# A change to a kernel

A Trainium2 kernel in raw Bass. Each change is traced through the code before it is run; then its result is given, and at the end why.

## The inputs

From the reference program:

~~~python
D_MODEL = 1024
BATCH = 1
SEQ = 256
DEPTH = 1
N_MIXERS = 4
HEAD_DIM = 64
N_Q_HEADS = D_MODEL // HEAD_DIM
N_KV_HEADS = 4
GQA_GROUP = N_Q_HEADS // N_KV_HEADS
ATTN_Q_DIM = N_Q_HEADS * HEAD_DIM
ATTN_KV_DIM = N_KV_HEADS * HEAD_DIM
ATTN_IN_DIM = ATTN_Q_DIM + 2 * ATTN_KV_DIM
SWA_WINDOW = 128
SWA_BLOCK = 128
MOBA_BLOCK = 256
MOBA_TOP_K = 3
MOBA_Q_CHUNK = 64
GLA_HEADS = 4
GLA_KEY_DIM = D_MODEL // (2 * GLA_HEADS)
GLA_VAL_DIM = D_MODEL // GLA_HEADS
GLA_GATE_RANK = 16
GLA_GATE_TEMP = 16.0
GLA_IN_DIM = 2 * GLA_HEADS * GLA_KEY_DIM + 2 * GLA_HEADS * GLA_VAL_DIM + GLA_GATE_RANK
HGRN_EXPAND = 128
HGRN_HEADS = D_MODEL // HGRN_EXPAND
HGRN_KEY_DIM = HGRN_EXPAND
HGRN_VAL_DIM = D_MODEL // HGRN_HEADS
HGRN_IN_DIM = 4 * D_MODEL
LIN_CHUNK = 64
D_FF = ((8 * D_MODEL + 3 * 256 - 1) // (3 * 256)) * 256
RMS_EPS = 1e-6
DEPTH_2 = 2
N_EVEN = (DEPTH_2 + 1) // 2
N_ODD = DEPTH_2 // 2
A_WIDTH = D_MODEL // 2
A_HEADS = 4
A_HEAD_DIM = A_WIDTH // A_HEADS
C_NOPE = 64
def setup_inputs(seed=0):
    out = dict(first_inputs(seed))
    for name, value in second_inputs(seed + 1).items():
        if name != "x":
            out[name + "_2"] = value
    return out
def setup_inputs(seed=0):
    import zlib
    import numpy as np
    out = dict(_drawn_inputs(seed))
    spreads = {}
    factors = {'norm_mix': 3.932,
     'norm_ffn': 3.049,
     'ab_norm_2': 3.131,
     'ab_head_g_2': 8.0,
     'ab_v_g_2': 6.694,
     'ab_bs_2': 6.406,
     'c_norm_2': 8.0,
     'c_q_g_2': 8.0,
     'c_kv_g_2': 8.0,
     'ffn_norm_2': 2.67,
     'final_norm_2': 2.84}
    for name, (base, spread) in spreads.items():
        noise = np.random.default_rng([zlib.crc32(name.encode()), seed]).standard_normal(out[name].shape)
        drawn = base * np.exp(spread * noise) if base else spread * noise
        out[name] = __import__('jax').numpy.asarray(drawn.astype(out[name].dtype))
    for name, factor in factors.items():
        out[name] = (out[name] * factor).astype(out[name].dtype)
    return out
~~~

## The kernel

This version passes the check below. Parts that the changes do not touch are left out, as marked.

~~~python
import math
from contextlib import ExitStack
import concourse.bass as bass
from concourse import mybir
F32 = mybir.dt.float32
F32R = mybir.dt.float32r
I32 = mybir.dt.int32
ALU = mybir.AluOpType
ACT = mybir.ActivationFunctionType
AX = mybir.AxisListType.X
P = 128
SEQ = 256
NT = SEQ // P
DM = 1024
KT = DM // P
# ... lines 16 to 21 left out
CW = 256
N1 = FF1 // CW
N2 = FF2 // CW
# ... lines 25 to 37 left out
SLOTS = 4
SLOT = 2048
class Chunk:
    def __init__(self, index, slot, use, prev, shape):
        self.index, self.slot, self.use, self.prev, self.shape = index, slot, use, prev, shape
def weight_schedule():
# ... lines 44 to 48 left out
    def add(phase, shape, slot=None):
# ... lines 50 to 57 left out
    for _ in range(6):
        add("swa_in", (KT, CW))
    for _ in range(4):
        add("swa_out", (2, DM))
    up, spare, gate, down = [cycle[(at[0] + i) % SLOTS] for i in range(SLOTS)]
    add("ffn1", (KT, CW), up)
    add("ffn1", (KT, CW), spare)
    for _ in range(N1 - 2):
        add("ffn1", (KT, CW), gate)
        add("ffn1", (2, DM), down)
        add("ffn1", (KT, CW), up)
    add("ffn1", (KT, CW), gate)
    add("ffn1", (KT, CW), up)
    add("ffn1", (2, DM), down)
    add("ffn1", (2, DM), spare)
    cycle[:] = gate, up, spare, down
    at[0] = 0
    for i in range(13):
        if i == 3:
            at[0] += 1
        add("ab_in", (KT // 2, 2 * CW) if i < 4 else (KT, 16 if i == 4 else CW))
    for _ in range(4):
        add("ab_out", (2, DM))
    def squared_relu(phase):
        add(phase, (KT, CW))
        add(phase, (KT, CW))
        for _ in range(N2 - 2):
            add(phase, (2, DM))
            add(phase, (KT, CW))
# ... lines 87 to 89 left out
    for n in (KVL + CR, KVL + CR, QL, QL):
        add("c_in", (KT // 2, n))
# ... lines 92 to 99 left out
def build(nc, t_in, out):
# ... lines 101 to 103 left out
    with ctx:
        def sb(name, shape, dt=F32):
            return ctx.enter_context(nc.sbuf_tensor(name, shape, dt))
        w_raw = [sb(f"w_raw{s}", [P, SLOT]) for s in range(SLOTS)]
        w_hi = [sb(f"w_hi{s}", [P, SLOT], F32R) for s in range(SLOTS)]
        w_lo = [sb(f"w_lo{s}", [P, SLOT], F32R) for s in range(SLOTS)]
        def view(ring, ch):
            k, n = ch.shape
# ... lines 112 to 119 stand in the diff
        ident = sb("ident", [P, P])
        swap = sb("swap", [P, P])
        sel = sb("sel", [AH, AH, P])
        wsT = sb("wsT", [P, BG, P])
        bs_all = sb("bs_all", [P, BG, P])
        dist = sb("dist", [P, SWA_COLS])
        gain_cols = sb("gain_cols", [P, KT])
        ARENA = 13700
        arena = sb("arena", [P, ARENA])
        ssq = sb("ssq", [P, NT, 2])
        mean_sq = sb("mean_sq", [P, NT])
        rstd = sb("rstd", [P, NT])
        var = sb("var", [P, NT])
        rsq = sb("rsq", [P, NT])
        minus_half = sb("minus_half", [P, 16])
        one = sb("one", [AH, 1])
        sinks = sb("sinks", [P, NQH])
        pcols = sb("pcols", [P, 48])
        gate_b = sb("gate_b", [16, 1])
        pos_i = sb("pos_i", [P, NT], I32)
        pos_f = sb("pos_f", [P, NT])
        freq = sb("freq", [P, HALF])
        ang = sb("ang", [P, NT, HALF])
        turns = sb("turns", [P, NT, HALF])
        cosr = sb("cosr", [P, NT, HALF])
        cos = sb("cos", [P, NT, HALF])
        sin = sb("sin", [P, NT, HALF])
        used = [0]
        def take(parts, *shape):
            n = math.prod(shape)
            a = arena[0:parts, used[0]:used[0] + n]
            used[0] += n
            assert used[0] <= ARENA, used[0]
            if len(shape) == 1:
                return a
            names = "abcd"[:len(shape)]
            return a.rearrange(f"p ({' '.join(names)}) -> p {' '.join(names)}",
                               **{names[i]: shape[i] for i in range(len(shape))})
# ... lines 158 to 163 stand in the diff
        swa_v = take(P, NT, NKV * HD)
        swa_s = take(P, 3, 4, SWA_COLS + 2)
        SWA_PARTS = ((0, 1 + P), (1 + P, 2 + SWA_COLS))
        swa_pT = take(P, 2, 12, P)
        x_cols = swa_pT.rearrange("p a b c -> p (a b c)")[:, 0:KT * SEQ].rearrange("p (k t c) -> p k t c", k=KT, t=NT)
# ... lines 169 to 206 left out
        uT_hi = w_hi[plain_slot][:].rearrange("p (t k c) -> p t k c", t=NT, k=KT)
        uT_lo = w_lo[plain_slot][:].rearrange("p (t k c) -> p t k c", t=NT, k=KT)
# ... lines 209 to 249 left out
        psum = ctx.enter_context(nc.psum_tensor("bank", [P, 8, 512], F32))
        bank = [psum[:, i] for i in range(8)]
        S = {n: ctx.enter_context(nc.semaphore(n)) for n in (
            "hi_done lo_done mm_done acc_done head_loaded head3_loaded head4_loaded xq0_loaded xq1_loaded xq2_loaded xq3_loaded head_hi head_lo x0_loaded x1_loaded sinks_loaded small_loaded ws_loaded pos_loaded "
            "gain_loaded cgain_loaded consts_ready dist_step "
            "resid_ready ssq_ready rstd_ready xn_ready t_psum xTh_ready xTl_ready "
            "rope_angle rope_ready "
# ... lines 257 to 263 stand in the diff
            "qk_padded conv_begun conv_ready qk_ready v1_ready u_ready vb_ready sig_ready "
            "vb_sumsq vb_rstd vn_ready sp_psum sp_read nM_psum e_exp e_ready st_psum w_ready num_psum num_ready "
            "h_sumsq h_rstd hn_ready hT_psum ab_full ab_hi ab_lo pads_ready "
# ... lines 267 to 296 left out
        V_TILE = (5, 3)
        HALF_D = (slice(0, DM // 2), slice(DM // 2, DM))
        def half_turn(n, t, j):
# ... lines 300 to 305 stand in the diff
            return t, k, bank[LAT_BANK[i]][:, 0:(k.stop - k.start) * P].rearrange("p (k c) -> p k c", c=P)
        def mixed(ch, e, cols):
            return view(w_raw, ch).rearrange("p k (h e) -> p k h e", e=e)[:, :, :, cols]
# ... lines 309 to 332 left out
        def _(sp):
# ... lines 334 to 343 left out
            def load(ch, src, it=0, stride=0):
                if ch.prev is not None:
                    sp.wait_ge(S["lo_done"], ch.prev + 1 + it * stride)
                sp.dma_start(view(w_raw, ch), src).then_inc(loaded[ch.slot], 16)
# ... lines 348 to 355 left out
            for q, done in enumerate((S["head_loaded"], S["head1_loaded"], S["head2_loaded"], loaded[head[0].slot])):
                k = slice(2 * q, 2 * q + 2)
                sp.dma_start(x_cols[:, k], t_in["x_quarters"][q]).then_inc(S[f"xq{q}_loaded"], 16)
                if q:
                    sp.dma_start(view(w_raw, head[0])[:, k], w[5][:, k]).then_inc(done, 16)
            for half, done in enumerate((S["head3_loaded"], loaded[head[1].slot])):
                k = slice(4 * half, 4 * half + 4)
                sp.dma_start(view(w_raw, head[1])[:, k], w[4][:, k]).then_inc(done, 16)
            for t, done in enumerate((S["head4_loaded"], loaded[head[2].slot])):
                sp.dma_start(x_res[:, t], t_in["x"][0, t * P:(t + 1) * P]).then_inc(S[("x0_loaded", "x1_loaded")[t]], 16)
                k = slice(4 * t, 4 * t + 4)
                sp.dma_start(view(w_raw, head[2])[:, k], w[0][:, k]).then_inc(done, 16)
# ... lines 368 to 377 left out
            load(c[1], gu[:, :, N1])
# ... lines 379 to 433 left out
        def _(pool):
# ... lines 435 to 499 left out
            pool.wait_ge(S["mm_done"], sched["ab_in"][3].index + 1)
# ... lines 501 to 545 left out
        def _(act):
# ... lines 547 to 552 left out
            act.dma_start(view(w_raw, sched["swa_in"][0])[:, 0:2], t_in["swa_w_in_blocks"][5][:, 0:2]).then_inc(S["head_loaded"], 16)
            split = [0]
            def high(ch, it=0, stride=0):
                act.wait_ge(loaded[ch.slot], 16 * (ch.use + 1) + it * (16 if stride else 0))
                if ch.prev is not None:
                    act.wait_ge(S["mm_done"], ch.prev + 1 + it * stride)
                act.activation(view(w_hi, ch), view(w_raw, ch), ACT.Copy).then_inc(S["hi_done"], 1)
            def high_half(ch, half):
                if half == 0:
                    act.wait_ge(loaded[ch.slot], 16 * (ch.use + 1))
                    act.wait_ge(S["mm_done"], ch.prev + 1)
                ins = act.activation(view(w_hi, ch)[:, half], view(w_raw, ch)[:, half], ACT.Copy)
# ... lines 565 to 570 left out
            def sum_squares(n, t, js=(0, 1)):
                for j in js:
                    if n == 0:
                        act.wait_ge(S[("x0_loaded", "x1_loaded")[t]], 16)
                    elif n == 3:
                        act.wait_ge(S["xn_ready"], xn_turn(2, t, j))
                        act.activation(squares[:, t, HALF_D[j]], x_res[:, t, HALF_D[j]], ACT.Square, scale=DM ** -0.5,
# ... lines 578 to 583 left out
                    aside = (ab_junk if n == 2 else squares if n in UNSCALED else x_norm)[:, t, HALF_D[j]]
                    act.activation(aside, x_res[:, t, HALF_D[j]], ACT.Square, scale=DM ** -0.5,
                                   accum_out=ssq[:, t, j:j + 1]).then_inc(S["ssq_ready"], 1)
# ... lines 587 to 594 stand in the diff
                sum_squares(n, 1)
                transposed_high(use, 1)
                high_upto(then)
# ... lines 598 to 602 left out
            def head_x_high(q):
                act.wait_ge(S[f"xq{q}_loaded"], 16)
                for k in (2 * q, 2 * q + 1):
                    last = act.activation(xT_hi[:, :, k, :], x_cols[:, k], ACT.Copy, scale=gain_cols[:, k:k + 1])
                last.then_inc(S["xTh_ready"], 1)
            def head_high(ch, at, ready, done):
                act.wait_ge(ready, 16)
                act.activation(view(w_hi, ch)[:, at], view(w_raw, ch)[:, at], ACT.Copy).then_inc(done, 1)
            act.wait_ge(S["warm_ready"], 1)
            act.activation(cosr[:, 0, 0:NT], warm[:, 0:NT], ACT.Square)
# ... lines 613 to 624 left out
            act.wait_ge(S["mm_done"], c[0].index + 1)
            act.wait_ge(S["rstd_ready"], NT)
            for t in range(NT):
                last = act.activation(swa_v[:, t], bank[V_TILE[t]][:, 0:CW], ACT.Copy, scale=rstd[:, t:t + 1])
# ... lines 629 to 639 left out
            def swa_transposed(g, u):
# ... lines 641 to 643 left out
                act.activation(swa_pT[:, g % 2, 4 * u:4 * u + 4, :].rearrange("p a b -> p (a b)"),
                               bank[SWA_PT_BANK[g][u]][:], ACT.Copy).then_inc(S["swa_pt_ready"], 1)
            def swa_operand(g):
                act.wait_ge(S["swa_o_psum"], g + 1)
                act.activation(xT_hi[:, :, 2 * g:2 * g + 2, :], bank[3][:].rearrange("p (k t c) -> p t k c", t=NT, k=2),
                               ACT.Copy).then_inc(S["swa_oh_ready"], 1)
# ... lines 650 to 679 left out
            c = sched["ffn1"]
            enter(1, 1, c[3].index + 1)
            def silu_gate(ch, i, it=0):
# ... lines 683 to 688 stand in the diff
            def first_hidden_high(transposed, count, ready):
                act.wait_ge(S[transposed], count)
                act.activation(ff_hi[0][:], bank[2][:].rearrange("p (a b) -> p a b", a=2), ACT.Copy).then_inc(S[ready], 1)
            silu_gate(c[0], 0)
            high_upto(c[3].index + 1)
            first_hidden_high("ff1_t", 1, "ff1_hi")
            high_upto(c[4].index + 1)
            silu_gate(c[2], 1)
            high(c[5])
            high(c[6])
# ... lines 699 to 710 stand in the diff
                high(ch)
            silu_gate(c[-4], N1 - 1)
            split[0] = c[-1].index + 1
            high_upto(c[-1].index + 2)
            hidden_high(N1 - 1, buf=1)
            c = sched["ab_in"]
            def plain_high(t):
                for half in range(2):
                    act.wait_ge(S["t_psum"], 4 * (2 - 1) + 2 * t + half + 1)
                    act.activation(uT_hi[:, t, 4 * half:4 * half + 4, :].rearrange("p k c -> p (k c)"),
# ... lines 721 to 728 stand in the diff
                    act.activation(ab_v1[:, t, :, 0:AD], bank[4 + t][:].rearrange("p (a b) -> p a b", a=AH),
                                   ACT.Copy, scale=ab_rc[:, t:t + 1]).then_inc(S["v1_ready"], 1)
            def spatial_values():
                act.wait_ge(S["mm_done"], c[3].index + 1)
# ... lines 733 to 735 left out
            def token_factors():
                act.wait_ge(S["ab_rc_ready"], NT)
                for t in range(NT):
                    last = act.activation(ab_diag[:, t], ident[:], ACT.Copy, scale=ab_rc[:, t:t + 1])
# ... lines 740 to 759 left out
            act.wait_ge(S["mm_done"], c[4].index + 1)
# ... lines 761 to 765 left out
            for i in range(4):
                ch = c[5 + i]
                act.wait_ge(S["mm_done"], ch.index + 1)
                act.activation(ab_pad[:, 2 * i:2 * i + 2, 2:2 + SEQ], pairs(5 + i), ACT.Copy).then_inc(S["qk_padded"], 1)
                for f in range(2):
                    j = 8 * (CONV // 2) + 2 * i + f
                    last = act.activation(ab_cv[:, 2 * i + f], pairs(5 + i)[:, f], ACT.Copy, scale=pcols[:, j:j + 1])
# ... lines 773 to 778 left out
            def gating_u(i):
                ch = c[9 + i]
                act.wait_ge(S["mm_done"], ch.index + 1)
                act.activation(ab_u[:, 2 * i:2 * i + 2, :], pairs(9 + i), ACT.Gelu_apprx_tanh).then_inc(S["u_ready"], 1)
            def output_gate(i):
                ch = c[11 + i]
                act.wait_ge(S["mm_done"], ch.index + 1)
# ... lines 786 to 793 left out
            def numerators(h):
                for d in range(2):
                    act.wait_ge(S["num_psum"], 2 * h + d + 1)
                    act.activation(ab_num[:, d, h], bank[4 + d][:, 0:2 * (AD + 1)].rearrange("p (t v) -> p t v", t=NT),
                                   ACT.Copy).then_inc(S["num_ready"], 1)
            def full_high(j):
                act.wait_ge(S["ab_full"], j + 1)
                k = ab_slot[j]
                act.activation(xT_hi[:, :, k, :], ab_cv[:, j, :].rearrange("p (t c) -> p t c", t=NT),
                               ACT.Copy).then_inc(S["ab_hi"], 1)
            act.wait_ge(S["conv_ready"], 4)
            act.activation(ab_pad[:, :, 0:SEQ], ab_cv[:], ACT.Silu).then_inc(S["qk_ready"], 1)
# ... lines 806 to 832 left out
            def relu_square(f, ch, i, buf, it=0):
                act.wait_ge(S["mm_done"], ch.index + 1 + 4 * it)
                if not (f == 0 and i == 0):
                    act.wait_ge(S["ff2_lo"], N2 * f + i + 2 * it)
# ... lines 837 to 842 stand in the diff
                act.activation(ff_act[:], bank[0][:].rearrange("p (a b) -> p a b", a=2), ACT.Relu).then_inc(S["ff2_relu"], 1)
                first_hidden_high("ff2_t", f + 1, "ff2_hi")
                for t in range(NT):
                    sum_squares((4, 6)[f], t)
                high_upto(c[4].index + 1)
                relu_square(f, c[1], 1, 1)
                high_upto(c[5].index + 1)
                if f == 0:
                    act.wait_ge(S["rope_angle"], 1)
                    act.activation(sin[:], ang[:], ACT.Sin)
# ... lines 853 to 862 stand in the diff
                relu_square(f, c[-5], N2 - 2, 0)
                high_upto(c[-1].index + 2)
                relu_square(f, c[-3], N2 - 1, 1)
# ... lines 866 to 875 left out
            def latent_squares(i):
# ... lines 877 to 879 left out
                else:
                    act.wait_ge(S["mm_done"], sched["c_in"][(3, 1)[j]].index + 1)
# ... lines 882 to 884 left out
                act.activation(x_norm[:, t, a], bank[4 + 2 * t + 1 - j][:, 0:a.stop - a.start], ACT.Square,
                               scale=(QL, KVL)[j] ** -0.5, accum_out=c_ss[:, t, j:j + 1]).then_inc(S["c_ssq"], 1)
            def latent_high(i):
                act.wait_ge(S["c_t_psum"], i + 1)
                t, k, src = latent_psum(i)
                act.activation(xT_hi[:, t, k, :], src, ACT.Copy).then_inc(S["c_xh"], 1)
            def high_values(ch):
                act.wait_ge(loaded[ch.slot], 16 * (ch.use + 1))
                act.wait_ge(S["mm_done"], ch.prev + 1)
                act.activation(headed(value_part(w_hi, ch), CV), raw_values(ch), ACT.Copy).then_inc(S["c_vh"], 1)
            def high_keys(ch):
                act.activation(headed(nope_part(w_hi, ch), CN), raw_nope(ch), ACT.Copy).then_inc(S["hi_done"], 1)
                split[0] += 1
            def high_queries(ch):
                act.wait_ge(loaded[ch.slot], 16 * (ch.use + 1))
                act.wait_ge(S["mm_done"], ch.prev + 1)
                act.activation(headed(nope_part(w_hi, ch), CN), raw_nope(ch), ACT.Copy)
                act.activation(headed(rope_part(w_hi, ch), CR), raw_rope(ch), ACT.Copy).then_inc(S["hi_done"], 1)
                split[0] += 1
            def values(count, i, t):
                act.wait_ge(S["c_v_psum"], count)
                act.activation(c_v[:, t, i * 512:(i + 1) * 512], bank[V_BANK[i][t]][:], ACT.Copy).then_inc(S["c_v_ready"], 1)
            def query_tiles(n):
                act.wait_ge(S["c_qn_psum"], n + 1)
                act.activation(c_qn[:, 2 * n:2 * n + 2, :].rearrange("p a b -> p (a b)"), bank[QN_BANK[n]][:],
                               ACT.Copy, scale=-SCALE).then_inc(S["c_qn_ready"], 1)
            def rope_raw(j):
                act.wait_ge(S["mm_done"], sched["c_uq"][2 * j + 1].index + 1)
                act.activation(c_raw[:, j], bank[QR_BANK[j]][:], ACT.Copy).then_inc(S["c_raw_ready"], 1)
# ... lines 914 to 926 left out
            act.activation(c_cs.rearrange("p a b -> p (a b)"), bank[1][:], ACT.Copy, scale=-SCALE).then_inc(S["c_cs_ready"], 1)
# ... lines 928 to 940 left out
            act.activation(c_kr, bank[4][:, 0:SEQ], ACT.Copy).then_inc(S["c_krT_ready"], 1)
# ... lines 942 to 955 left out
            def denominators(n):
# ... lines 957 to 959 left out
                act.activation(c_R, bank[1][:], ACT.Copy).then_inc(S["c_R_ready"], 1)
            def output_high(n):
                act.wait_ge(S["c_of_ready"], n + 1)
                act.activation(xT_hi[:, :, 2 * n:2 * n + 2, :], features(c_of), ACT.Copy).then_inc(S["c_oh"], 1)
# ... lines 964 to 984 left out
        def _(dve):
# ... lines 986 to 992 left out
            def low(ch, it=0, stride=0):
                dve.wait_ge(S["hi_done"], ch.index + 1 + it * stride)
                dve.tensor_tensor(view(w_lo, ch), view(w_raw, ch), view(w_hi, ch).bitcast(F32),
                                  ALU.subtract).then_inc(S["lo_done"], 1)
            def low_half(ch, half):
                if half == 0:
                    dve.wait_ge(S["hi_done"], ch.index + 1)
                ins = dve.tensor_tensor(view(w_lo, ch)[:, half], view(w_raw, ch)[:, half],
                                        view(w_hi, ch)[:, half].bitcast(F32), ALU.subtract)
# ... lines 1002 to 1012 left out
                                             in1=gain[:, n % 2, d], op0=ALU.mult, op1=ALU.mult).then_inc(S["xn_ready"], 1)
            def transposed_low(n, t, halves=(0, 1)):
# ... lines 1015 to 1022 stand in the diff
                    d = HALF_D[j]
                    if (t, j) == (1, 1):
                        dve.wait_ge(S["mm_done"], sched[phase_of_norm[n]][-1].index + 1)
# ... lines 1026 to 1036 left out
            def enter(use, n, second, then):
                def part(half):
                    dve.wait_ge(S["hi_done"], second.index + 1)
                    k = slice(4 * half, 4 * half + 4)
                    return dve.tensor_tensor(view(w_lo, second)[:, k], view(w_raw, second)[:, k],
                                             view(w_hi, second)[:, k].bitcast(F32), ALU.subtract)
# ... lines 1043 to 1058 left out
            def enter_deferred(use, n, then, second=None):
                def part(half):
# ... lines 1061 to 1063 left out
                    return dve.tensor_tensor(view(w_lo, second)[:, k], view(w_raw, second)[:, k],
                                             view(w_hi, second)[:, k].bitcast(F32), ALU.subtract)
# ... lines 1066 to 1105 left out
            def head_x_low(q):
                dve.wait_ge(S["xTh_ready"], q + 1)
# ... lines 1108 to 1111 left out
            def head_low(ch, at, ready, count, done):
                dve.wait_ge(ready, count)
                dve.tensor_tensor(view(w_lo, ch)[:, at], view(w_raw, ch)[:, at], view(w_hi, ch)[:, at].bitcast(F32),
                                  ALU.subtract).then_inc(done, 1)
# ... lines 1116 to 1133 left out
            dve.wait_ge(S["mm_done"], c[1].index + 1)
# ... lines 1135 to 1142 left out
            def queries(i):
                dve.wait_ge(S["mm_done"], c[2 + i].index + 1)
# ... lines 1145 to 1161 left out
            def swa_maxima(g):
# ... lines 1163 to 1165 left out
                for t, (a, b) in enumerate(SWA_PARTS):
                    last = dve.tensor_reduce(swa_mx[:, t, hs], swa_s[:, g % 3, :, a:b], axis=AX, op=ALU.max)
# ... lines 1168 to 1177 left out
            def swa_operand(g):
                dve.wait_ge(S["swa_oh_ready"], g + 1)
                k = slice(2 * g, 2 * g + 2)
                dve.tensor_tensor(xT_lo[:, :, k, :], bank[3][:].rearrange("p (k t c) -> p t k c", t=NT, k=2),
                                  xT_hi[:, :, k, :].bitcast(F32), ALU.subtract).then_inc(S["swa_ol_ready"], 1)
# ... lines 1183 to 1214 left out
            swa_operand(3)
            low_upto(o[0].index + 1 + SLOTS)
            c = sched["ffn1"]
# ... lines 1218 to 1227 stand in the diff
                                  ff_hi[0][:].bitcast(F32), ALU.subtract).then_inc(S[ready], 1)
            enter(1, 1, c[1], c[3].index + 1)
            dve.wait_ge(S["ff1_sg"], 1)
            dve.wait_ge(S["mm_done"], c[1].index + 1)
            dve.tensor_tensor(ff_h[:], ff_act[:], bank[1][:].rearrange("p (a b) -> p a b", a=2),
                              ALU.mult).then_inc(S["ff1_h"], 1)
            first_hidden_low("ff1_hi", 1, "ff1_lo")
            low_upto(c[4].index + 1)
            low(c[5])
            low(c[6])
# ... lines 1238 to 1251 stand in the diff
            low_upto(c[-1].index + 2)
            hidden(c[-3], N1 - 1, buf=1)
            c = sched["ab_in"]
# ... lines 1255 to 1262 left out
            def plain_low(t, halves=(0, 1)):
                for half in halves:
                    dve.wait_ge(S["ab_uh"], 2 * t + half + 1)
                    k = slice(4 * half, 4 * half + 4)
                    dve.tensor_tensor(uT_lo[:, t, k, :].rearrange("p k c -> p (k c)"), bank[2 * t + half][:],
                                      uT_hi[:, t, k, :].rearrange("p k c -> p (k c)").bitcast(F32),
                                      ALU.subtract).then_inc(S["ab_ul"], 1)
# ... lines 1270 to 1317 left out
            def gate_rows():
                dve.wait_ge(S["g_ln_ready"], 1)
                step(dve.scalar_tensor_tensor(out=g_w, in0=g4[:, 1:4:2, :], scalar=0.0, in1=g_w,
                                              op0=ALU.min, op1=ALU.subtract))
# ... lines 1322 to 1325 left out
                step(dve.tensor_tensor(g_am[:, 0:2], g4[:, 0:4:2, :], g_B, ALU.subtract))
# ... lines 1327 to 1343 left out
            dve.tensor_reduce(ab_ss[:], ab_sq[:], axis=AX, op=ALU.add).then_inc(S["vb_sumsq"], 1)
# ... lines 1345 to 1353 left out
            def full_low(j):
                dve.wait_ge(S["ab_hi"], j + 1)
                k = ab_slot[j]
                dve.tensor_tensor(xT_lo[:, :, k, :], ab_cv[:, j, :].rearrange("p (t c) -> p t c", t=NT),
                                  xT_hi[:, :, k, :].bitcast(F32), ALU.subtract).then_inc(S["ab_lo"], 1)
# ... lines 1359 to 1379 left out
            def sumsq_of_outputs(p):
# ... lines 1381 to 1400 left out
                dve.tensor_reduce(ab_ss[:, 4 * p:4 * p + 4], ab_sq[:, 4 * p:4 * p + 4], axis=AX,
# ... lines 1402 to 1435 left out
            def hidden2(f, i, buf, it=0):
                dve.wait_ge(S["ff2_relu"], N2 * f + i + 1 + 2 * it)
                dve.tensor_tensor(ff_h[:], ff_act[:], ff_act[:], ALU.mult).then_inc(S["ff2_h"], 1)
# ... lines 1439 to 1444 stand in the diff
                dve.tensor_tensor(ff_h[:], ff_act[:], ff_act[:], ALU.mult).then_inc(S["ff2_h"], 1)
                first_hidden_low("ff2_hi", N2 * f + 1, "ff2_lo")
                low_upto(c[4].index + 1)
                hidden2(f, 1, 1)
                low_upto(c[5].index + 1)
                squared_factor((4, 6)[f])
# ... lines 1451 to 1459 stand in the diff
                split[0] = c[-3].index + 1
                low_upto(c[-2].index + 1)
                hidden2(f, N2 - 2, 0)
                low_upto(c[-1].index + 2)
                hidden2(f, N2 - 1, 1)
# ... lines 1465 to 1493 left out
            def latent_low(i):
                dve.wait_ge(S["c_xh"], i + 1)
                t, k, src = latent_psum(i)
                dve.tensor_tensor(xT_lo[:, t, k, :], src, xT_hi[:, t, k, :].bitcast(F32), ALU.subtract).then_inc(S["c_xl"], 1)
            def rope_key(t):
# ... lines 1499 to 1505 left out
                dve.tensor_tensor(c_kr4[:, t, :, 0:HALF], c_krt[:, 0, t:t + 1].broadcast_to(four),
                                  c_krt[:, 1, t:t + 1].broadcast_to(four), ALU.subtract)
                dve.tensor_tensor(c_kr4[:, t, :, HALF:CR], c_krt[:, 2, t:t + 1].broadcast_to(four),
                                  c_krt[:, 3, t:t + 1].broadcast_to(four), ALU.add).then_inc(S["c_kr4_ready"], 1)
            def low_values(i):
                ch = sched["c_ukv"][i]
                dve.wait_ge(S["c_vh"], i + 1)
                dve.tensor_tensor(headed(value_part(w_lo, ch), CV), raw_values(ch), headed(value_part(w_hi, ch), CV).bitcast(F32),
                                  ALU.subtract).then_inc(S["c_vl"], 1)
            def low_keys(i):
                ch = sched["c_ukv"][i]
                dve.wait_ge(S["hi_done"], ch.index + 1)
                dve.tensor_tensor(headed(nope_part(w_lo, ch), CN), raw_nope(ch), headed(nope_part(w_hi, ch), CN).bitcast(F32),
                                  ALU.subtract).then_inc(S["lo_done"], 1)
                split[0] += 1
            def low_queries(ch):
                dve.wait_ge(S["hi_done"], ch.index + 1)
                dve.tensor_tensor(headed(nope_part(w_lo, ch), CN), raw_nope(ch), headed(nope_part(w_hi, ch), CN).bitcast(F32),
                                  ALU.subtract)
                dve.tensor_tensor(headed(rope_part(w_lo, ch), CR), raw_rope(ch), headed(rope_part(w_hi, ch), CR).bitcast(F32),
                                  ALU.subtract).then_inc(S["lo_done"], 1)
                split[0] += 1
            def key_tiles(i, m):
                if m == 0:
                    dve.wait_ge(S["c_k_psum"], i + 1)
                else:
                    dve.wait_ge(S["mm_done"], sched["c_ukv"][i].index + 1)
# ... lines 1533 to 1575 left out
            def maxima(p):
                dve.wait_ge(S["c_scores"], p + 1)
                b = score_bank(p, 0)
                dve.tensor_reduce(c_nm[:, p].rearrange("p e t -> p (e t)"), psum[:, b:b + 2].rearrange("p b (t k) -> p (b t) k", t=NT),
                                  axis=AX, op=ALU.min).then_inc(S["c_nmax"], 1)
# ... lines 1581 to 1584 left out
            def transposed_p(p):
# ... lines 1586 to 1588 left out
                dve.tensor_copy(c_pT[:, p % 2].rearrange("p e k c -> p e (k c)"), psum[:, 2:4]).then_inc(S["c_pt_ready"], 1)
# ... lines 1590 to 1595 left out
            def output_low(n):
                dve.wait_ge(S["c_oh"], n + 1)
                k = slice(2 * n, 2 * n + 2)
                dve.tensor_tensor(xT_lo[:, :, k, :], features(c_of), xT_hi[:, :, k, :].bitcast(F32),
                                  ALU.subtract).then_inc(S["c_ol"], 1)
# ... lines 1601 to 1629 left out
        def _(pe):
# ... lines 1631 to 1634 left out
            def arrived(ch, it=0, stride=0):
                pe.wait_ge(S["lo_done"], ch.index + 1 + it * stride)
            def feature_major(ch, dst, between=None):
                hi, lo = view(w_hi, ch), view(w_lo, ch)
                n = ch.shape[1]
                for f in range(max(1, n // P)):
                    w = min(n, P)
                    o = dst[0:w, f * SEQ:(f + 1) * SEQ].rearrange("p (t c) -> p t c", t=NT)
                    if f == 1 and between:
                        between()
                    for k in range(KT):
                        if ch.index in (1, 2) and f == 0 and k == KT // 2:
# ... lines 1647 to 1652 stand in the diff
                for t in ts:
                    for k in range(kts):
                        if low_count and k % 4 == 0:
# ... lines 1656 to 1659 left out
                        last = product(dst[t], xT_hi[:, t, k0 + k, :], xT_lo[:, t, k0 + k, :], hi[:, k, :], lo[:, k, :],
# ... lines 1661 to 1663 left out
                    if t == NT - 1:
                        last.then_inc(S["mm_done"], 1)
            def accumulate(ch, stat_hi, stat_lo, first=False, end=False, ts=(0, 1), js=(0, 1), phase_end=False, norm=None,
                           done=(1, 1)):
                hi, lo = view(w_hi, ch), view(w_lo, ch)
                for t in ts:
                    for j in js:
                        if norm and (t, j) == ((1, 0) if norm in UNSCALED else (1, 1)):
                            transpose_tile(0, norm)
                        for k in range(2):
                            last = product(bank[4 + 2 * t + j][:], stat_hi(t, k), stat_lo(t, k),
                                           hi[:, k, 512 * j:512 * j + 512], lo[:, k, 512 * j:512 * j + 512],
# ... lines 1676 to 1678 left out
                    if (t, j) == done:
                        last.then_inc(S["mm_done"], 1)
            def operand_out(ch, i, **more):
                arrived(ch)
                accumulate(ch, lambda t, k: xT_hi[:, t, 2 * i + k, :], lambda t, k: xT_lo[:, t, 2 * i + k, :], **more)
# ... lines 1684 to 1709 left out
            def whole(ch, dst, **more):
                arrived(ch)
                feature_major(ch, dst, **more)
            def hidden_transposes(ready, count, done):
                def blocks():
                    pe.wait_ge(S[ready], count)
                    for k in range(2):
                        for t in range(NT):
                            at = (NT * k + t) * P
                            last = pe.transpose(bank[2][:, at:at + P], ff_h[:, t, k * P:(k + 1) * P], ident[:])
# ... lines 1720 to 1733 left out
            def head_values(q):
# ... lines 1735 to 1739 left out
                hi, lo = view(w_hi, c[0]), view(w_lo, c[0])
# ... lines 1741 to 1747 left out
            last.then_inc(S["mm_done"], 1)
# ... lines 1749 to 1862 left out
            def down(ch, i, it=0, buf=0, **more):
                arrived(ch, it, 3)
                pe.wait_ge(S["ff1_lo"], i + 1 + it)
                accumulate(ch, lambda t, k: ff_hi[buf][:, k, t * P:(t + 1) * P],
                           lambda t, k: ff_lo[buf][:, k, t * P:(t + 1) * P], **more)
            def gate(ch, i, it=0, **more):
                arrived(ch, it, 3)
                pe.wait_ge(S["ff1_sg"], i + it)
                feature_major(ch, bank[0], **more)
            first, second = by_tile(c[0], halves(0)), by_tile(c[1], halves(1))
            first(0, low_count=4 + 1)
            second(0, at=((4, lambda: transpose_tile(1, 1, (0,))), (6, lambda: transpose_tile(1, 1, (1,)))))
            first(1, low_count=4 + 3)
            second(1)
# ... lines 1877 to 1892 stand in the diff
            down(c[-1], N1 - 1, buf=1, ts=(1,), end=True, phase_end=True, norm=3)
            c = sched["ab_in"]
            def projection(i):
                arrived(c[i])
                feature_major(c[i], bank[AB_BANK[i]])
            def plain_visit(i, t, low_count=None, at=()):
                if t == 0:
                    arrived(c[i])
                if low_count:
                    pe.wait_ge(S["ab_ul"], low_count)
                hi, lo = view(w_hi, c[i]), view(w_lo, c[i])
                half = i % 2
                for k in range(KT // 2):
# ... lines 1906 to 1908 left out
                    kt = KT // 2 * half + k
                    last = product(bank[4 + 2 * (i // 2) + t][:], uT_hi[:, t, kt, :], uT_lo[:, t, kt, :], hi[:, k, :], lo[:, k, :],
                                   half == 0 and k == 0, half == 1 and k == KT // 2 - 1)
                if t == NT - 1:
                    last.then_inc(S["mm_done"], 1)
# ... lines 1914 to 2025 left out
                    pe.wait_ge(S["ab_lo"], 8)
                operand_out(o[3], AB_OUT_ORDER[3], ts=(t,), end=True, phase_end=True, norm=4)
# ... lines 2028 to 2033 stand in the diff
                accumulate(ch, lambda t, k: ff_hi[buf][:, k, t * P:(t + 1) * P],
                           lambda t, k: ff_lo[buf][:, k, t * P:(t + 1) * P], **more)
            def squared_relu(f, use, n):
                c = sched[ffn_phases[f]]
# ... lines 2038 to 2051 stand in the diff
            squared_relu(0, 3, 4)
            c = sched["c_in"]
            def entry(part):
                def visit(t, low_count=None, at=()):
                    for i in range(2):
                        ch = c[2 * part + i]
                        if t == 0:
                            arrived(ch)
                        if low_count:
                            pe.wait_ge(S["xTl_ready"], low_count + i)
                        hi, lo = view(w_hi, ch), view(w_lo, ch)
                        o = bank[4 + 2 * t + part][:, 0:ch.shape[1]]
                        for k in range(4):
# ... lines 2065 to 2067 left out
                            last = product(o, xT_hi[:, t, 4 * i + k, :], xT_lo[:, t, 4 * i + k, :], hi[:, k, :], lo[:, k, :],
                                           i == 0 and k == 0, i == 1 and k == 3)
                        if t == NT - 1:
                            last.then_inc(S["mm_done"], 1)
# ... lines 2072 to 2087 left out
            def values(i, t):
# ... lines 2089 to 2091 left out
                hi, lo = value_part(w_hi, ch), value_part(w_lo, ch)
                for k in range(2):
                    last = product(bank[V_BANK[i][t]][:], xT_hi[:, t, 3 + k, :], xT_lo[:, t, 3 + k, :], hi[:, k], lo[:, k],
                                   k == 0, k == 1)
                last.then_inc(S["c_v_psum"], 1)
            def feature_tile(dst, hi, lo, tiles, j):
                for k in range(tiles.stop - tiles.start):
                    kk = tiles.start + k
                    last = product(dst.rearrange("p (t c) -> p t c", t=NT), hi[:, k, j * P:(j + 1) * P], lo[:, k, j * P:(j + 1) * P],
                                   xT_hi[:, :, kk, :], xT_lo[:, :, kk, :], k == 0, kk == tiles.stop - 1)
                return last
            def keys(i):
                ch = sched["c_ukv"][i]
                arrived(ch)
                hi, lo = nope_part(w_hi, ch), nope_part(w_lo, ch)
                for m in range(2):
                    for j in range(2):
                        last = feature_tile(bank[K_BANK[i][m]][:, j * SEQ:(j + 1) * SEQ], hi, lo, LAT_TILES[1], 2 * m + j)
                    last.then_inc(S["c_k_psum" if m == 0 else "mm_done"], 1)
            def queries(n):
                ch = sched["c_uq"][n]
                arrived(ch)
                hi, lo = nope_part(w_hi, ch), nope_part(w_lo, ch)
                for j in range(2):
                    last = feature_tile(bank[QN_BANK[n]][:, j * SEQ:(j + 1) * SEQ], hi, lo, LAT_TILES[0], j)
                last.then_inc(S["c_qn_psum"], 1)
                last = feature_tile(bank[QR_BANK[n // 2]][:, (n % 2) * SEQ:(n % 2 + 1) * SEQ], rope_part(w_hi, ch),
                                    rope_part(w_lo, ch), LAT_TILES[0], 0)
                last.then_inc(S["mm_done"], 1)
# ... lines 2121 to 2269 left out
~~~

## The check

Each version is built for the chip and then run in the instruction-level simulator with its race detector on. The run must end, and the outputs must be finite and agree with the reference within bounds. A version can fail by a data race, a semaphore race, a deadlock, NaN or inf, wrong values, a read of memory that it has not written, or a refusal by the build. The simulator fills memory that was never written with NaN and refuses most reads of bytes that still belong to an earlier tile.

## Change 1, to the kernel above

~~~diff
--- before.py
+++ after.py
@@ -112,8 +112,9 @@
             return ring[ch.slot][:, 0:k * n].rearrange("p (k n) -> p k n", k=k)
         x_res = sb("x_res", [P, NT, DM])
         x_norm = sb("x_norm", [P, NT, DM])
-        xT_hi = sb("xT_hi", [P, NT, KT, P], F32R)
-        xT_lo = sb("xT_lo", [P, NT, KT, P], F32R)
+        xT = sb("xT", [P, KT, 2, NT, P], F32R)
+        xT_hi = xT[:, :, 0].rearrange("p k t c -> p t k c")
+        xT_lo = xT[:, :, 1].rearrange("p k t c -> p t k c")
         gain = sb("gain", [P, 2, DM])
         ff_hi = [sb(f"ff_hi{i}", [P, 2, SEQ], F32R) for i in range(2)]
         ff_lo = [sb(f"ff_lo{i}", [P, 2, SEQ], F32R) for i in range(2)]
@@ -158,6 +159,7 @@
         ff_act = take(P, 2, SEQ)
         ff_h = take(P, 2, SEQ)
         squares = take(P, NT, DM)
+        ff_g = take(P, 2, SEQ)
         used[0] = 0
         swa_qT = take(P, 8, SEQ)
         swa_kT = take(P, NKV, SEQ)
@@ -257,7 +259,7 @@
             "act_chain dve_chain pool_chain ab_uh ab_ul ab_r2_ready ab_rc_ready ab_diag_ready ab_R_psum ab_scaled "
             "warm_ready gain_cols_loaded "
             "head1_loaded head2_loaded swa_rb_ready swa_R_psum swap_ready "
-            "ff1_sg ff1_h ff1_t ff1_hi ff1_lo ff2_t ff2_relu ff2_h ff2_hi ff2_lo "
+            "ff1_gs ff1_us ff2_sum ff1_sg ff1_h ff1_t ff1_hi ff1_lo ff2_t ff2_relu ff2_h ff2_hi ff2_lo "
             "swa_q_ready swa_k_ready swa_v_ready swa_scores swa_biased swa_nmax swa_probs swa_pt_psum "
             "swa_pt_ready swa_sinks_ready swa_normed swa_o_psum swa_oh_ready swa_ol_ready "
             "g_raw_ready g4_loaded g_abs_ready g_ln_ready g_rows_ready g_cols_psum g_cols_ready g_em_ready "
@@ -300,6 +302,10 @@
             return 2 * turn[n, t] - 1 + j
         def xn_turn(n, t, j):
             return 2 * xn_order.index((n, t)) + 1 + j - 2 * NT
+        def by_k(b):
+            return b.rearrange("p (k c) -> p k c", c=P)
+        def main_and_cross(b):
+            return psum[:, b:b + 2].rearrange("p f (s c) -> p f c s", s=2)
         def latent_psum(i):
             t, j = LATENTS[i]
             k = LAT_TILES[j]
@@ -587,8 +593,8 @@
             def transposed_high(n, t, halves=(0, 1)):
                 for half in halves:
                     act.wait_ge(S["t_psum"], 4 * (n - 1) + 2 * t + half + 1)
-                    act.activation(xT_hi[:, t, 4 * half:4 * half + 4, :].rearrange("p k c -> p (k c)"),
-                                   bank[2 * t + half][:], ACT.Copy).then_inc(S["xTh_ready"], 1)
+                    act.activation(xT_hi[:, t, 4 * half:4 * half + 4, :],
+                                   by_k(bank[2 * t + half]), ACT.Copy).then_inc(S["xTh_ready"], 1)
             def enter(use, n, then):
                 sum_squares(n, 0)
                 transposed_high(use, 0)
@@ -683,6 +689,9 @@
                 act.wait_ge(S["mm_done"], ch.index + 1 + 3 * it)
                 act.activation(ff_act[:], bank[0][:].rearrange("p (a b) -> p a b", a=2),
                                ACT.Silu).then_inc(S["ff1_sg"], 1)
+            def silu_of_sum(i, it=0):
+                act.wait_ge(S["ff1_gs"], i - 1 + it)
+                act.activation(ff_act[:], ff_g[:], ACT.Silu).then_inc(S["ff1_sg"], 1)
             def hidden_high(i, it=0, buf=0):
                 act.wait_ge(S["ff1_h"], i + 1 + it)
                 act.activation(ff_hi[buf][:], ff_h[:], ACT.Copy).then_inc(S["ff1_hi"], 1)
@@ -699,12 +708,12 @@
             hidden_high(1)
             high(c[7])
             with act.Fori(0, N1 - 4) as it:
-                silu_gate(c[5], 2, it)
+                silu_of_sum(2, it)
                 high(c[8], it, 3)
                 high(c[9], it, 3)
                 hidden_high(2, it)
                 high(c[10], it, 3)
-            silu_gate(c[-7], N1 - 2)
+            silu_of_sum(N1 - 2)
             high(c[-4])
             hidden_high(N1 - 2)
             for ch in c[-3:]:
@@ -721,8 +730,8 @@
                                    bank[2 * t + half][:], ACT.Copy).then_inc(S["ab_uh"], 1)
             def scaled_high(t, half):
                 act.wait_ge(S["ab_scaled"], 2 * t + half + 1)
-                act.activation(xT_hi[:, t, 4 * half:4 * half + 4, :].rearrange("p k c -> p (k c)"),
-                               bank[2 * t + half][:], ACT.Copy).then_inc(S["xTh_ready"], 1)
+                act.activation(xT_hi[:, t, 4 * half:4 * half + 4, :],
+                               by_k(bank[2 * t + half]), ACT.Copy).then_inc(S["xTh_ready"], 1)
             def mixing_values():
                 act.wait_ge(S["mm_done"], c[1].index + 1)
                 for t in range(NT):
@@ -837,6 +846,12 @@
                 act.activation(ff_act[:], bank[buf][:].rearrange("p (a b) -> p a b", a=2), ACT.Relu).then_inc(S["ff2_relu"], 1)
                 act.wait_ge(S["ff2_relu"], N2 * f + i + 1 + 2 * it)
                 act.activation(ff_hi[buf][:], ff_act[:], ACT.Square).then_inc(S["ff2_hi"], 1)
+            def relu_square_of_sum(f, i, buf, it=0):
+                act.wait_ge(S["ff2_sum"], (N2 - 4) * f + i - 1 + 2 * it)
+                act.wait_ge(S["ff2_lo"], N2 * f + i + 2 * it)
+                act.activation(ff_act[:], ff_g[:], ACT.Relu).then_inc(S["ff2_relu"], 1)
+                act.wait_ge(S["ff2_relu"], N2 * f + i + 1 + 2 * it)
+                act.activation(ff_hi[buf][:], ff_act[:], ACT.Square).then_inc(S["ff2_hi"], 1)
             def squared_relu(f, after):
                 c = sched[ffn_phases[f]]
                 act.wait_ge(S["mm_done"], c[0].index + 1)
@@ -853,10 +868,10 @@
                     act.activation(cos[:], cosr[:], ACT.Sin).then_inc(S["rope_ready"], 1)
                 with act.Fori(0, N2 // 2 - 2) as it:
                     high(c[6], it, 4)
-                    relu_square(f, c[3], 2, 0, it)
+                    relu_square_of_sum(f, 2, 0, it)
                     high(c[7], it, 4)
                     high(c[8], it, 4)
-                    relu_square(f, c[5], 3, 1, it)
+                    relu_square_of_sum(f, 3, 1, it)
                     high(c[9], it, 4)
                 split[0] = c[-3].index + 1
                 high_upto(c[-2].index + 1)
@@ -1015,8 +1030,7 @@
                 for half in halves:
                     dve.wait_ge(S["xTh_ready"], 4 * n + 2 * t + half + 1)
                     k = slice(4 * half, 4 * half + 4)
-                    dve.tensor_tensor(xT_lo[:, t, k, :].rearrange("p k c -> p (k c)"), bank[2 * t + half][:],
-                                      xT_hi[:, t, k, :].rearrange("p k c -> p (k c)").bitcast(F32),
+                    dve.tensor_tensor(xT_lo[:, t, k, :], by_k(bank[2 * t + half]), xT_hi[:, t, k, :].bitcast(F32),
                                       ALU.subtract).then_inc(S["xTl_ready"], 1)
             def add_residual(n, t, js=(0, 1)):
                 for j in js:
@@ -1218,10 +1232,21 @@
             def hidden(ch, i, it=0, buf=0):
                 dve.wait_ge(S["ff1_sg"], i + 1 + it)
                 dve.wait_ge(S["mm_done"], ch.index + 1 + 3 * it)
-                dve.tensor_tensor(ff_h[:], ff_act[:], bank[1][:].rearrange("p (a b) -> p a b", a=2),
+                dve.tensor_tensor(ff_h[:], ff_act[:], bank[2][:].rearrange("p (a b) -> p a b", a=2),
                                   ALU.mult).then_inc(S["ff1_h"], 1)
                 dve.wait_ge(S["ff1_hi"], i + 1 + it)
                 dve.tensor_tensor(ff_lo[buf][:], ff_h[:], ff_hi[buf][:].bitcast(F32), ALU.subtract).then_inc(S["ff1_lo"], 1)
+            def gate_sum(ch, i, it=0):
+                dve.wait_ge(S["mm_done"], ch.index + 1 + 3 * it)
+                dve.tensor_reduce(ff_g[:], main_and_cross(0), axis=AX, op=ALU.add).then_inc(S["ff1_gs"], 1)
+            def hidden_of_sum(ch, i, it=0):
+                dve.wait_ge(S["ff1_sg"], i + 1 + it)
+                dve.wait_ge(S["mm_done"], ch.index + 1 + 3 * it)
+                dve.tensor_reduce(ff_g[:], main_and_cross(2), axis=AX, op=ALU.add).then_inc(S["ff1_us"], 1)
+                dve.wait_ge(S["ff1_us"], i - 1 + it)
+                dve.tensor_tensor(ff_h[:], ff_act[:], ff_g[:], ALU.mult).then_inc(S["ff1_h"], 1)
+                dve.wait_ge(S["ff1_hi"], i + 1 + it)
+                dve.tensor_tensor(ff_lo[0][:], ff_h[:], ff_hi[0][:].bitcast(F32), ALU.subtract).then_inc(S["ff1_lo"], 1)
             def first_hidden_low(high, count, ready):
                 dve.wait_ge(S[high], count)
                 dve.tensor_tensor(ff_lo[0][:], bank[2][:].rearrange("p (a b) -> p a b", a=2),
@@ -1238,14 +1263,16 @@
             hidden(c[4], 1)
             low(c[7])
             with dve.Fori(0, N1 - 4) as it:
+                gate_sum(c[5], 2, it)
                 low(c[8], it, 3)
                 low(c[9], it, 3)
-                hidden(c[7], 2, it)
+                hidden_of_sum(c[7], 2, it)
                 low(c[10], it, 3)
+            gate_sum(c[-7], N1 - 2)
             low(c[-4])
             dve.wait_ge(S["gain_loaded"], 16 * 3)
             step(dve.tensor_tensor(both_gains, gain[:, 0], gain[:, 1], ALU.mult))
-            hidden(c[-5], N1 - 2)
+            hidden_of_sum(c[-5], N1 - 2)
             for ch in c[-3:]:
                 low(ch)
             split[0] = c[-1].index + 1
@@ -1439,6 +1466,9 @@
                 dve.wait_ge(S["ff2_h"], N2 * f + i + 1 + 2 * it)
                 dve.wait_ge(S["ff2_hi"], N2 * f + i + 1 + 2 * it)
                 dve.tensor_tensor(ff_lo[buf][:], ff_h[:], ff_hi[buf][:].bitcast(F32), ALU.subtract).then_inc(S["ff2_lo"], 1)
+            def up_sum(f, ch, i, it=0):
+                dve.wait_ge(S["mm_done"], ch.index + 1 + 4 * it)
+                dve.tensor_reduce(ff_g[:], main_and_cross(2 * (i % 2)), axis=AX, op=ALU.add).then_inc(S["ff2_sum"], 1)
             def squared_relu(f, after):
                 c = sched[ffn_phases[f]]
                 dve.wait_ge(S["ff2_relu"], N2 * f + 1)
@@ -1451,9 +1481,11 @@
                 if f == 0:
                     rope_angles()
                 with dve.Fori(0, N2 // 2 - 2) as it:
+                    up_sum(f, c[3], 2, it)
                     low(c[6], it, 4)
                     hidden2(f, 2, 0, it)
                     low(c[7], it, 4)
+                    up_sum(f, c[5], 3, it)
                     low(c[8], it, 4)
                     hidden2(f, 3, 1, it)
                     low(c[9], it, 4)
@@ -1647,6 +1679,15 @@
                             arrived(ch)
                         last = product(o, hi[:, k, f * w:(f + 1) * w], lo[:, k, f * w:(f + 1) * w],
                                        xT_hi[:, :, k, :], xT_lo[:, :, k, :], k == 0, k == KT - 1)
+                last.then_inc(S["mm_done"], 1)
+            def feature_stacked(ch, b):
+                hi, lo = view(w_hi, ch), view(w_lo, ch)
+                for f in range(2):
+                    for k in range(KT):
+                        pe.matmul(bank[b + f], hi[:, k, f * P:(f + 1) * P], xT[:, k].rearrange("p s t c -> p (s t c)"),
+                                  start=k == 0, stop=False)
+                        last = pe.matmul(bank[b + f][:, 0:SEQ], lo[:, k, f * P:(f + 1) * P],
+                                         xT[:, k, 0].rearrange("p t c -> p (t c)"), start=False, stop=k == KT - 1)
                 last.then_inc(S["mm_done"], 1)
             def token_major(ch, dst, kts=KT, k0=0, ts=(0, 1), tile0=None, low_count=None, at=()):
                 hi, lo = view(w_hi, ch), view(w_lo, ch)
@@ -1877,16 +1918,18 @@
             gate(c[2], 1, between=hidden_transposes("ff1_h", 1, "ff1_t"))
             down(c[3], 0, first=True)
             arrived(c[4])
-            feature_major(c[4], bank[1])
+            feature_major(c[4], bank[2])
             with pe.Fori(0, N1 - 3) as it:
-                gate(c[5], 2, it)
+                arrived(c[5], it, 3)
+                pe.wait_ge(S["ff1_sg"], 2 + it)
+                feature_stacked(c[5], 0)
                 down(c[6], 1, it)
                 arrived(c[7], it, 3)
-                feature_major(c[7], bank[1])
+                feature_stacked(c[7], 2)
             gate(c[-4], N1 - 1)
             arrived(c[-3])
             pe.wait_ge(S["ff1_h"], N1 - 1)
-            feature_major(c[-3], bank[1])
+            feature_major(c[-3], bank[2])
             down(c[-2], N1 - 2, ts=(0,))
             down(c[-1], N1 - 1, buf=1, ts=(0,), end=True, phase_end=True)
             down(c[-2], N1 - 2, ts=(1,))
@@ -2028,6 +2071,9 @@
             def up2(ch, buf, it=0):
                 arrived(ch, it, 4)
                 feature_major(ch, bank[buf])
+            def up2_stacked(ch, buf, it=0):
+                arrived(ch, it, 4)
+                feature_stacked(ch, 2 * buf)
             def down2(f, ch, i, buf, it=0, **more):
                 arrived(ch, it, 4)
                 pe.wait_ge(S["ff2_lo"], N2 * f + i + 1 + 2 * it)
@@ -2038,14 +2084,19 @@
                 enter(use, n, [by_tile(c[0], halves(0))])
                 whole(c[1], bank[1], between=hidden_transposes("ff2_h", N2 * f + 1, "ff2_t"))
                 down2(f, c[2], 0, 0, first=True)
-                up2(c[3], 0)
+                pe.wait_ge(S["ff2_relu"], N2 * f + 2)
+                up2_stacked(c[3], 0)
                 down2(f, c[4], 1, 1)
-                up2(c[5], 1)
-                with pe.Fori(0, N2 // 2 - 2) as it:
+                up2_stacked(c[5], 1)
+                with pe.Fori(0, N2 // 2 - 3) as it:
                     down2(f, c[6], 2, 0, it)
-                    up2(c[7], 0, it)
+                    up2_stacked(c[7], 0, it)
                     down2(f, c[8], 3, 1, it)
-                    up2(c[9], 1, it)
+                    up2_stacked(c[9], 1, it)
+                down2(f, c[-6], N2 - 4, 0)
+                up2(c[-5], 0)
+                down2(f, c[-4], N2 - 3, 1)
+                up2(c[-3], 1)
                 for t in range(NT):
                     down2(f, c[-2], N2 - 2, 0, ts=(t,))
                     down2(f, c[-1], N2 - 1, 1, ts=(t,), end=True, phase_end=True, norm=(5, None)[f])
~~~

### Trace

1. Hunks in order.
- `xT` [P, KT, 2, NT, P] replaces two tensors; `xT_hi`/`xT_lo` become rearranged views.
- `ff_g` is taken in the arena after `squares`.
- Semaphores `ff1_gs ff1_us ff2_sum` are added.
- `by_k` and `main_and_cross` are added.
- `transposed_high`, `scaled_high` and `transposed_low` use unflattened operands.
- ACT gains `silu_of_sum` and `relu_square_of_sum`, used in the loops and the FFN1 tail.
- DVE gains `gate_sum`, `hidden_of_sum` and `up_sum`; `hidden` reads bank 2 instead of 1.
- PE gains `feature_stacked` and `up2_stacked`; FFN1 uses banks 0-1 for gate and 2-3 for up; FFN2 peels its last pair and gains a wait on `ff2_relu`.

2. Layout. `xT[:, :, 0]` is p k t c, and the views restore p t k c. `xT_hi[:, t, 4*half:4*half+4, :]` is [128, 4, 128] with k stride 512, and `by_k` gives [128, 4, 128]. The old flattening would no longer describe uniform bytes, and all three printed users were changed. `swa_operand`, `full_high`, `latent_high` and `output_high` index without flattening. The total is still 4096 words per partition. Uses in left-out lines cannot be checked.

3. Arithmetic of `feature_stacked`. `xT[:, k]` flattened is 512 contiguous words: hi tokens, then lo tokens. The hi-weight matmul fills one bank: columns 0:256 receive hi·hi and 256:512 receive hi·lo. The lo-weight matmul adds lo·hi into 0:256. Does `start` destroy a partial? It is true only at k=0 on the full-bank matmul, issued first in that bank; every later matmul adds where bits are set. Each f has its own bank, so the second `start` cannot clear the first. The Trainium skill allows 512 output columns and calls the last-matmul flag without effect, so the cross half never carrying `stop=True` does not change values.

4. `main_and_cross(b)` is [128, 2, 256, 2]; reducing X over s yields [128, 2, 256], the shape of `ff_g`. It is one PSUM input with an fp32 SBUF output on DVE, and `maxima` already reduces over two banks.

5. Space of `ff_g`. If `ff_act` starts the arena at 0, then `ff_h` is at 512, `squares` at 1024:3072 and `ff_g` at 3072:3584. On the swa side, `swa_qT` takes 2048 and `swa_kT` 1024, so `swa_v` lies on those same bytes. Its last readers are attention matmuls, before FFN1; `gate_sum` waits on a later `mm_done`. Later ab and c views and `both_gains`, written during the FFN1 tail, have left-out offsets. An overlap there cannot be judged.

6. FFN1 counts. D_FF = 2816 gives N1 = 11 if FF1 is D_FF. The schedule has 33 chunks. PE loops 8 times: gates c[5]..c[26] and ups c[7]..c[28], for i = 2..9. ACT and DVE loop 7 times (i = 2..8), then do i = 9 with c[-7] = c[26] and c[-5] = c[28]. `ff1_gs` is waited at 1..7, then 8; DVE increments it 8 times. `ff1_us` matches likewise.

7. FFN1 banks, entry. Does `feature_major(c[4], bank[2])` overtake readers of the transposed hidden tile? `down(c[3], 0)` first waits `ff1_lo` ≥ 1; that follows `first_hidden_low`, which itself follows ACT's read. Bank 1, overwritten by `feature_stacked(c[5], 0)`, was read by the first `ff_h` product, which precedes `ff1_lo` = 1 through `ff1_h`, `ff1_t` and `ff1_hi`. Bank 0 is covered by `pe.wait_ge(S["ff1_sg"], 2 + it)`. Bank 2 was read by `hidden(c[4], 1)`, and `down(c[6], 1, 0)` waits `ff1_lo` ≥ 2. Bank 3 held entry transposes; `first(1, low_count=4 + 3)` waits on those lows, though its inner lines are left out.

8. FFN1, it = 1 and last. `ff1_sg` ≥ 3 means `silu_of_sum(2, 0)` ended, which required `ff1_gs` ≥ 1, so banks 0-1 were read. `ff1_lo` ≥ 3 means both reads of `hidden_of_sum` are over, so banks 2-3 are free. After it = 7, the tail `gate` waits `ff1_sg` ≥ 10, and c[-3] into bank 2 waits `ff1_h` ≥ 10, set after i = 9 was summed. `hidden(c[-3])` reads bank 2, matching the writer.

9. FFN1 SBUF hazards. `ff_g` is overwritten by the up sum only after `ff1_sg` ≥ i+1, so ACT has read it. The product waits `ff1_us`, closing DVE's own read-after-write. The next `gate_sum` follows the `ff1_hi` wait, which follows that product. `ff_act` is rewritten after `hidden_high(i-1)`, which waits `ff1_h`. `ff_hi[0]` is rewritten after `ff1_h`, hence after `mm_done` of the up chunk, which PE issues after the previous down; matmuls complete in order.

10. Does the earlier DVE wait close a cycle? At it = 0, `gate_sum` needs c[5], whose low precedes the loop. At it = 1 it needs c[8], lowered at it = 0, plus `ff1_lo` ≥ 2 and `ff1_sg` ≥ 3, both already reachable. ACT's `high(c[8])` needs `mm_done` of c[5], the previous use of the gate slot. No cycle appears; the tail's c[26] was lowered at it = 6.

11. FFN2 counts. Two stacked chunks precede the PE loop and N2-6 are inside, so i = 2..N2-3. DVE and ACT run N2/2-2 trips of two, also i = 2..N2-3. `(N2 - 4) * f + i - 1 + 2 * it` starts at 1, 2 and matches the increments, also for f = 1. The peeled c[-6], c[-5], c[-4], c[-3] are down N2-4, up N2-2, down N2-3, up N2-1; `relu_square` reads those ups from banks 0 and 1.

12. FFN2 banks. The first stacked write covers bank 1, still holding chunk 1; `pe.wait_ge(S["ff2_relu"], N2 * f + 2)` closes it. That relu needs `ff2_lo` ≥ N2f+1 and highs up to c[4], whose old users PE has finished, so it does not hang. Banks 2-3 for c[5] follow the `ff2_lo` waits. In the loop, `down2(i)` waits for chunk i's low, after its sum was taken. The peeled bank 1 write needs chunk N2-4 summed; `down2(..., N2 - 4, 0)` waits for that.

13. FFN2 `ff_g`: `up_sum` for 3 follows `hidden2(2)`, which waits `ff2_relu` ≥ N2f+3, so ACT's read is complete. `relu_square_of_sum` dropped its direct `mm_done` wait, but `ff2_sum` is incremented after that same wait, so `ff_hi[buf]` stays ordered behind `down2(i-2)`. A prior suspicion of a lost order does not hold.

14. Weighing. No printed line yields a fault. What remains is left-out arena views over 3072:3584 and unseen uses of `xT_hi`. The riskiest new access is the stacked write over bank 1 in FFN2, closed by the `ff2_relu` wait. The forecast is a pass.

Verdict before the run: it passes the check (chance of passing: 80 in 100).

### Result

The version passed the check. It also gave the right result on a Trainium2 chip.

## Why change 1 passed

A near version deadlocked:

~~~text
DeadlockException: Deadlock detected!
simulate(): machine quiescent with 19 timeline(s) still parked — deadlock:
  core 0 I-1612: parked on SemWait { wait: SyncWait { sync_type: semaphore, id: 100, ant_name: Some("hi_done"), wait_mode: sem_ge_reg, wait_value: None, wait_reg: Some("DVE_tmp_1609") }, receive_overhead_ns: 7 }
  core 0 I-3282: parked on SemWait { wait: SyncWait { sync_type: semaphore, id: 101, ant_name: Some("lo_done"), wait_mode: sem_ge_reg, wait_value: None, wait_reg: Some("PE_tmp_3278") }, receive_overhead_ns: 12 }
[cut]
~~~

From that version to this one:

~~~diff
--- before.py
+++ after.py
@@ -1264,11 +1264,11 @@
             low(c[7])
             with dve.Fori(0, N1 - 4) as it:
+                gate_sum(c[5], 2, it)
                 low(c[8], it, 3)
-                gate_sum(c[5], 2, it)
                 low(c[9], it, 3)
                 hidden_of_sum(c[7], 2, it)
                 low(c[10], it, 3)
+            gate_sum(c[-7], N1 - 2)
             low(c[-4])
-            gate_sum(c[-7], N1 - 2)
             dve.wait_ge(S["gain_loaded"], 16 * 3)
             step(dve.tensor_tensor(both_gains, gain[:, 0], gain[:, 1], ALU.mult))
~~~

The tightest spot is the FFN1 loop, where DVE and ACT wait on each other. In ACT's body `silu_of_sum(2, it)` comes before `high(c[8], it, 3)`, and it waits `ff1_gs`, which only `gate_sum` raises. So DVE must issue `gate_sum(c[5], 2, it)` before `low(c[8], it, 3)`, which waits `hi_done` for c[8]. The passing order does this. `gate_sum` needs only `mm_done` of c[5], whose low half was made before the loop or one trip earlier.

The near version put `low(c[8], it, 3)` first. DVE then waits for `high(c[8])`, while ACT stands before it at `ff1_gs` ≥ 1: a cycle. The message shows a DVE wait on `hi_done` and a PE wait on `lo_done`, both against a register, as loop waits are. These are likely c[8] at the first trip and the gate of PE's second trip. ACT's parked wait is cut, so the pair is not named.

The tail had the same inversion: `low(c[-4])` before `gate_sum(c[-7], N1 - 2)`, against ACT's `silu_of_sum(N1 - 2)` before `high(c[-4])`. That it would hang by itself is not run.

The rule comes from the code: each engine takes its waits in program order. The passing version ran correctly on the chip; the near version has no chip run shown.

The trace in hindsight. Step 10 decided it: it asked whether the new DVE wait closes a cycle and followed c[5], c[8] and c[26] correctly. It named `mm_done` for ACT's `high(c[8])` but not the `silu_of_sum` standing before it, so the order of `gate_sum` and `low(c[8])`, the line that matters, was never stated as what keeps the loop alive. Step 14 ranked the bank 1 write in FFN2 as riskiest instead.



Step 5 assumed the arena start of `ff_act` and left the later views open; step 6 assumed FF1 is D_FF; steps 2 and 7 rested partly on left-out lines. The pass settles those doubts for this check: no harmful overlap with `ff_g` and no misread `xT_hi` showed.

To carry over. When a change inserts a new DVE-to-ACT handoff into loops where the two engines already hand weights to each other, list both bodies in order and check that no wait placed before the new increment depends on work the other engine does after waiting for it, in the loop and in its peeled tail.
